# A change to a kernel

A Trainium2 kernel in Tile for eight cores. Each change is traced through the code before it is run; then its result is given, and at the end why.

## The inputs

From the reference program:

~~~python
D_MODEL = 1024
BATCH = 1
SEQ = 512
DEPTH = 2
DEC_BATCH = 1
DEC_SEQ = 256
PAST_LEN = 128
D_MIX = D_MODEL
N_GROUPS = 4
W_GROUP = D_MIX // N_GROUPS
H_A = 4
NOPE_A = 64
ROPE_A = 32
V_A = W_GROUP // H_A
Q_LORA = 192
KV_LORA = 128
H_B = 4
DK_B = 32
DV_B = W_GROUP // H_B
W_C = W_GROUP
H_C = 4
BW_C = W_C // H_C
CONV_W = 4
CONV_PAD_L = CONV_W // 2
LRU_C = 8.0
H_D = 4
KV_H_D = 2
HD_D = W_GROUP // H_D
GRID_W = 64
ROPE_THETA = 500000.0
ROPE_FRAC = 4
MLA_ROPE_THETA = 10000.0
AXIAL_THETA = 10000.0
Q_BLOCK = 128
EPS = 1e-6
IN_SIZES = (Q_LORA, KV_LORA, ROPE_A, W_GROUP,
            H_B * 2 * DK_B, H_B * 2 * DK_B, H_B * DV_B, W_GROUP,
            W_C, W_GROUP,
            H_D * HD_D, KV_H_D * HD_D, KV_H_D * HD_D, W_GROUP)
N_IN = sum(IN_SIZES)
kernel_name = 'hybrid_hymba_encoder_two_groups'
~~~

The reference program's inputs, by name, type and shape, before any split over the cores:

~~~text
x_prompt: bfloat16 [1, 512, 1024]
x_sample: bfloat16 [1, 256, 1024]
c_prompt: bfloat16 [1, 1024]
c_sample: bfloat16 [1, 1024]
ada_w: bfloat16 [2, 1024, 3072]
ada_b: bfloat16 [2, 3072]
norm_g: bfloat16 [2, 1024]
w_in: bfloat16 [2, 1024, 2912]
mla_q_norm: bfloat16 [2, 192]
mla_w_uq: bfloat16 [2, 192, 384]
mla_kv_norm: bfloat16 [2, 128]
mla_w_ukv: bfloat16 [2, 128, 512]
diff_lambda: bfloat16 [2, 4, 32]
diff_subln: bfloat16 [2, 64]
lru_conv_w: bfloat16 [2, 4, 256]
lru_conv_b: bfloat16 [2, 256]
lru_wa: bfloat16 [2, 2, 4, 64, 64]
lru_ba: bfloat16 [2, 2, 256]
lru_wx: bfloat16 [2, 2, 4, 64, 64]
lru_bx: bfloat16 [2, 2, 256]
lru_lambda: bfloat16 [2, 2, 256]
gqa_q_norm: bfloat16 [2, 64]
gqa_k_norm: bfloat16 [2, 64]
w_out: bfloat16 [2, 1024, 1024]
final_norm: bfloat16 [1024]
~~~

## The kernel

This version passes the check below. Parts that the changes do not touch are left out, as marked.

~~~python
import math
import numpy as np
# ... lines 3 to 8 stand in the diff
BF = mybir.dt.bfloat16
F16 = mybir.dt.float16
F32 = mybir.dt.float32
F32R = mybir.dt.float32r
I32 = mybir.dt.int32
RG = [list(range(8))]
EPS = 1e-6
def input_shard_spec():
    a8 = ("core_a", "core_b", "hbm")
    a4 = ("core_a", "core_b")
    return {
        "x_prompt": (None, a8, None),
        "x_sample": (None, a8, None),
        "ada_w": (None, None, a8),
        "ada_b": (None, a8),
        "lru_conv_w": (None, None, a4),
        "lru_conv_b": (None, a4),
        "lru_wa": (None, None, a4, None, "hbm"),
        "lru_wx": (None, None, a4, None, "hbm"),
# ... lines 28 to 35 left out
def _token_tables():
    out = np.zeros((8, 96, 352), np.float32)
    sel = _sel_tab()
    for r in range(8):
# ... lines 40 to 45 left out
        for g, f in enumerate((32 ** -0.5, 1.0)):
            out[r, :, 64 + 8 * g:72 + 8 * g] = np.concatenate([c, c], 1) * f
            out[r, :, 80 + 8 * g:88 + 8 * g] = np.concatenate([-s, s], 1) * f
        cr, sr = _rope_tab(t // 64, 16, 10000.0)
        cc, sc = _rope_tab(t % 64, 16, 10000.0)
        out[r, :, 96:160] = np.concatenate([cr, cr, cc, cc], 1)
        out[r, :, 160:224] = np.concatenate([-sr, sr, -sc, sc], 1)
    return out
def _const_tab():
    c = np.zeros((128, 512), np.float32)
    c[:, 0:128] = np.eye(128)
    c[0:64, 128 + 64:128 + 128] = np.eye(64)
    c[64:96, 128 + 96:128 + 128] = np.eye(32)
    c[64:96, 352:384] = np.eye(32)
    c[96:128, 352:384] = np.eye(32)
    c[:, 384:512] = 1.0
    return c.astype(ml_dtypes.bfloat16)
def _sel_tab():
    s = np.zeros((2, 64, 128), np.float32)
    for h in range(2):
        s[h, :, 0:64] = np.eye(64)
        for o in range(32):
# ... lines 68 to 75 stand in the diff
    def on(self, name):
        return self.t[name]["eng"]
    def add(self, name, eng, dur, deps, fn, alloc=(), uses=(), lat=0.0, rel=0.0, bias=0.0, alt=None):
        assert name not in self.t, name
        bias += self.bias.get(name, 0.0)
        if name in self.swap:
            eng, dur = alt
        self.t[name] = dict(eng=eng, dur=dur, deps=list(deps), fn=fn, alloc=list(alloc), uses=list(uses), lat=lat, rel=rel, bias=bias, alt=alt)
        self.order.append(name)
        return name
    def simulate(self):
        t = self.t
        succ = {n: [] for n in t}
        for n in t:
            for d in set(t[n]["deps"]):
                succ[d].append(n)
        prio = {}
        def hop(a, b):
            if t[a]["eng"] == t[b]["eng"]:
# ... lines 95 to 113 left out
        ready = {n: t[n]["rel"] for n in self.order if not wait[n]}
        now = 0.0
        while ready:
            best = None
            nxt = []
            for n, r in ready.items():
# ... lines 120 to 130 left out
                if r <= now + 1e-9:
                    p = prio[n] + x["bias"]
                    if best is None or p > best[0]:
                        best = (p, n)
                else:
                    nxt.append(r)
# ... lines 137 to 144 left out
            del ready[n]
            starts.append((now, len(starts), n))
            e = now + x["dur"]
            end[n] = e
            eng_free[x["eng"]] = e
            for m in succ[n]:
                wait[m] -= 1
                if not wait[m]:
                    ready[m] = max([t[m]["rel"]] + [end[d] + t[d]["lat"] + hop(d, m) for d in t[m]["deps"]])
            for b in [b for tag, b in x["alloc"]] + x["uses"]:
                left[b].discard(n)
                if not left[b]:
                    free_at[users[b][0]].append(max(end[m] for m in users[b][1]))
        assert len(end) == len(t), [n for n in t if n not in end]
        return starts, end, prio
    def run(self):
        starts, end, prio = self.simulate()
        t = self.t
        last = None
# ... lines 164 to 170 stand in the diff
def kernel(tc, ins, outs):
    nc = tc.nc
    V, S, G, T, Y = nc.vector, nc.scalar, nc.gpsimd, nc.tensor, nc.sync
    tok_d = nc.inline_tensor(_token_tables(), name="toktab")
    con_d = nc.inline_tensor(_const_tab(), name="contab")
    def bc(ap, axis, n):
        u = ap.unsqueeze(axis)
        sh = list(u.shape)
        sh[axis] = n
        return u.to_broadcast(sh)
    with tc.sbuf_pool(name="one", bufs=1) as P1, tc.sbuf_pool(name="wk", bufs=1) as PW, tc.psum_pool(name="ps", bufs=1) as PP, tc.manual_schedule(engines={mybir.EngineType.SP, mybir.EngineType.Pool}):
        NB = {"z": 3, "u": 3, "x": 1, "f": 1}
        def ps(shape, dt=F32, name="pst"):
            if name[0] == "z" or name in ("smaj", "convps", "gateps", "xo"):
                tag = "z"
            elif name in ("latps", "qps", "kvps", "qkps", "vps", "ptps", "xps", "ogp", "vecT", "vec2T", "modps0", "vecN", "yp", "xcp"):
                tag = "u"
            elif name == "warm":
                tag = "f"
# ... lines 190 to 192 left out
        vec = P1.tile([22, 128], BF, name="vec")
        vecn = P1.tile([16, 128], BF, name="vecn")
        vec2 = P1.tile([20, 128], BF, name="vec2")
# ... lines 196 to 200 left out
        xin = P1.tile([96, 1024], BF, name="xin", tag="xin")
        con = P1.tile([128, 512], BF, name="con")
        Y.dma_start(out=vec[0:8], in_=ins["c_prompt"].rearrange("o (k p) -> (o k) p", p=128))
        S.dma_start(out=xin[0:64], in_=ins["x_prompt"][0])
        Y.dma_start(out=vec[8:16], in_=ins["c_sample"].rearrange("o (k p) -> (o k) p", p=128))
        S.dma_start(out=xin[64:96], in_=ins["x_sample"][0])
        Y.dma_start(out=con[:], in_=con_d[:])
        S.dma_start(out=vec[16:22], in_=ins["ada_b"].rearrange("l (k p) -> (l k) p", p=128))
        ada = []
        ada.append(P1.tile([128, 8, 384], BF, name="ada0", tag="ada"))
        Y.dma_start(out=ada[0][:], in_=ins["ada_w"][0].rearrange("(k p) d -> p k d", p=128))
# ... lines 212 to 219 left out
        def load_g(l, names, Q):
            w = ins["w_in"][l].rearrange("(k p) d -> p k d", p=128)
            out = {}
            for name in names:
                width, parts = GR[name]
                t = P1.tile([128, 8, width], BF, name=f"w_{name}_{l}", tag="w_" + name)
# ... lines 226 to 231 left out
        def load_g2():
            t = P1.tile([128, 8, 512], BF, name="w_g2_0", tag="w_g2")
            w = ins["w_in"][0].rearrange("(k p) d -> p k d", p=128)
            WT[0]["g2"] = t
            return [lambda h=h: Y.dma_start(out=t[:, 4 * h:4 * h + 4, :], in_=w[:, 4 * h:4 * h + 4, 608:1120]) for h in range(2)]
        def load_wo(l, Q):
            t = P1.tile([128, 8, 1024], BF, name=f"w_out_{l}", tag="w_out")
            Q.dma_start(out=t[:], in_=ins["w_out"][l].rearrange("(k p) d -> p k d", p=128))
            return t
        WT = [{}, {}]
        S.dma_start(out=vecn[:], in_=ins["norm_g"].rearrange("l (k p) -> (l k) p", p=128))
# ... lines 243 to 246 left out
        wuq = P1.tile([96, 4, 384], BF, name="wuq")
        wukv = P1.tile([128, 2, 512], BF, name="wukv")
        bro = P1.tile([96, 640], BF, name="bro")
        sel = tok[0:64, 224:352]
        gwb = P1.tile([64, 2, 4, 32], BF, name="gwb")
# ... lines 252 to 260 left out
        vecT_ps = ps([128, 22], BF, "vecT")
# ... lines 262 to 265 left out
        cth = P1.tile([128, 16], F32, name="cth")
        S.activation(cth[:], vecT[:, 0:16], AF.Tanh, scale=0.5)
        csl = P1.tile([128, 16], F32, name="csl")
        V.scalar_tensor_tensor(csl[:], cth[:], 1.0, vecT[:, 0:16], op0=ALU.add, op1=ALU.mult)
# ... lines 270 to 275 left out
        xps = ps([128, 8, 96], BF, "xps")
# ... lines 277 to 292 left out
        def mod_add(l, mp):
            mine = P1.tile([128, 3, 2], F32, name=f"modm{l}")
# ... lines 295 to 298 left out
        def mod_ag(l, mine):
            allm = P1.tile([128, 8, 6], F32, name=f"mod{l}")
            MA[l] = allm
            with tc.collective(replica_groups=RG, shared_outs=[allm[:]], sems=1) as cc:
                (r,) = cc.sems
                inc = cc.remote_dma_broadcast_einops(allm[:], mine[:].rearrange("p a b -> p (a b)"), remote_sem=r, repeat="R p f -> S p R f")
                cc.wait_inc(r, inc, acquire=[allm[:]])
# ... lines 306 to 319 left out
        def params_lat():
            vp2 = ps([128, 20], BF, "vec2T")
# ... lines 322 to 333 left out
        def params_d(l):
# ... lines 335 to 339 left out
            for g, (a, b) in enumerate(((0, 4), (4, 6))):
# ... lines 341 to 377 left out
        def a2a(items):
            with tc.collective(replica_groups=RG, shared_outs=[d[:] for d, s, pt in items], sems=len(items)) as cc:
                incs = []
                for i, (d, s, pt) in enumerate(items):
                    incs.append(cc.remote_dma_broadcast_einops(d[:], s[:], remote_sem=cc.sems[i], rearrange=pt))
                for i, (d, s, pt) in enumerate(items):
                    cc.wait_inc(cc.sems[i], incs[i], acquire=[d[:]])
        TR = [(0, 64), (64, 96)]
        LD = {}
        pid = Y.partition_id()
        Y.dma_start(out=tok[:], in_=tok_d[bass.ds(pid, 1)].rearrange("o p f -> (o p) f"))
        Y.dma_start(out=vec2[0:2], in_=ins["mla_kv_norm"][:])
        Y.dma_start(out=vec2[2:6, 0:96], in_=ins["mla_q_norm"].rearrange("l (c p) -> (l c) p", p=96))
        Y.dma_start(out=vec2[6:8, 0:64], in_=ins["lru_ba"].rearrange("l d c -> l (d c)"))
        Y.dma_start(out=vec2[6:8, 64:128], in_=ins["lru_bx"].rearrange("l d c -> l (d c)"))
        Y.dma_start(out=vec2[8:10, 0:64], in_=ins["lru_lambda"].rearrange("l d c -> l (d c)"))
        Y.dma_start(out=vec2[10:18, 0:64], in_=ins["lru_conv_w"].rearrange("l j c -> (l j) c"))
        Y.dma_start(out=vec2[18:20, 0:64], in_=ins["lru_conv_b"][:])
        def load_rest():
# ... lines 397 to 399 left out
            Y.dma_start(out=bro[:, 0:128], in_=ins["gqa_q_norm"].rearrange("l d -> (l d)").partition_broadcast(96))
            Y.dma_start(out=bro[:, 128:256], in_=ins["gqa_k_norm"].rearrange("l d -> (l d)").partition_broadcast(96))
            Y.dma_start(out=bro[:, 256:384], in_=ins["diff_subln"].rearrange("l d -> (l d)").partition_broadcast(96))
            Y.dma_start(out=bro[:, 384:640], in_=ins["diff_lambda"].rearrange("l a b -> (l a b)").partition_broadcast(96))
            Y.dma_start(out=gwb[:, 0], in_=ins["lru_wa"][:, :, 0].rearrange("l d i o -> i (l d) o"))
            Y.dma_start(out=gwb[:, 1], in_=ins["lru_wx"][:, :, 0].rearrange("l d i o -> i (l d) o"))
            WT[0].update(load_g(0, ["g3"], Y))
            Y.dma_start(out=wuq[:], in_=ins["mla_w_uq"].rearrange("l (c p) n -> p (l c) n", p=96))
            Y.dma_start(out=wukv[:], in_=ins["mla_w_ukv"].rearrange("l p n -> p l n"))
            WT[0]["g5"] = P1.tile([128, 8, 512], BF, name="w_g5_0", tag="w_g5")
            Y.dma_start(out=WT[0]["g5"][:, :, 0:256], in_=ins["w_in"][0].rearrange("(k p) d -> p k d", p=128)[:, :, 352:608])
        def load_mid():
            Y.dma_start(out=scr[:], in_=LD["rBv"][0:1, 0, 0:16])
            Y.dma_start(out=WT[0]["g5"][:, :, 256:512], in_=ins["w_in"][0].rearrange("(k p) d -> p k d", p=128)[:, :, 1376:1632])
            ada.append(P1.tile([128, 8, 384], BF, name="ada1", tag="ada"))
            Y.dma_start(out=ada[1][:], in_=ins["ada_w"][1].rearrange("(k p) d -> p k d", p=128))
# ... lines 416 to 419 left out
        fin = {}
# ... lines 421 to 429 left out
        for l in range(2):
            p = PR[l]
            W = WT[l]
            P = Plan({"z": 3, "u": 3, "x": 1, "Psb": 3, "PT": 3}, fill, BIAS[l], SWAP[l])
            B = {}
            PL[0] = P
            add = P.add
            def rel(nm):
                return REL[nm] if l == 0 else 0.0
            def table(name, which, deps):
                return add(name, "ACT", 1.28, deps, lambda: S.preload_act_table_set(which))
            def chain(base, v, shape, tag, deps, dur, out, scale=1.0, uses=()):
                def f0():
                    B[out] = PW.tile(shape, F32, name="rq_y", tag="rqy" + tag)
                    S.activation(B[out][:], v(), AF.Ln, bias=epsb[0:shape[0], :], scale=scale)
                add(f"{base}0", "ACT", dur, deps, f0, uses=uses)
                return add(f"{base}1", "ACT", dur, [f"{base}0"], lambda: S.activation(B[out][:], B[out][:], AF.Exp, scale=-0.5))
            if l == 0:
                def f():
# ... lines 449 to 455 stand in the diff
                add("m0m", "PE", 0.65, [], f, alloc=[("u", "mp0")], rel=1.3)
                def f():
                    B["mine0"] = mod_add(0, B["mp0"])
                add("m0a", "DVE", 0.25, ["m0m"], f, uses=["mp0"], lat=0.05)
                add("m0g", "POOL", 2.6, ["m0a"], lambda: mod_ag(0, B["mine0"]))
                add("ldrest", "SP", 0.5, ["m0g"], load_rest)
                add("m0f", "DVE", 0.16, ["m0g", "vnT"], lambda: mod_fin(0))
            if l == 1:
                fin["x"] = P1.tile([96, 1024], F32, name="xtok")
                fin["gy"] = P1.tile([128, 1536], F32, name="gtok", tag="ada")
                fin["g"] = fin["gy"][0:96, 0:1024]
                for hf_ in range(2):
                    def f1(hf_=hf_):
                        B[f"xtp{hf_}"] = ps([96, 4, 128], F32, "zxt")
                        for d in range(4):
                            T.transpose(B[f"xtp{hf_}"][:, d, :], xT[:, hf_ * 4 + d, :], ident)
                    def f2(hf_=hf_):
                        S.copy(fin["x"][:, hf_ * 512:hf_ * 512 + 512], B[f"xtp{hf_}"][:].rearrange("p a b -> p (a b)"))
                    def f3(hf_=hf_):
                        B[f"gtp{hf_}"] = ps([96, 4, 128], F32, "zgt")
                        for d in range(4):
                            for c, (a, b) in enumerate(TR):
                                T.matmul(B[f"gtp{hf_}"][a:b, d, :], mods[1][2][:, hf_ * 4 + d, c:c + 1].to_broadcast([128, b - a]), ident, start=True, stop=True)
                    def f4(hf_=hf_):
                        S.copy(fin["g"][:, hf_ * 512:hf_ * 512 + 512], B[f"gtp{hf_}"][:].rearrange("p a b -> p (a b)"))
                    add(f"xtp{hf_}", "PE", 0.65, [], f1, alloc=[("z", f"xtp{hf_}")], bias=-20.0, rel=0.9 if hf_ == 0 else 30.0)
                    add(f"xte{hf_}", "ACT", 0.48, [f"xtp{hf_}"], f2, uses=[f"xtp{hf_}"], bias=-20.0)
                    add(f"gtp{hf_}", "PE", 2.5, [], f3, alloc=[("z", f"gtp{hf_}")], bias=-20.0, rel=0.0 if hf_ == 0 else 30.0)
                    add(f"gte{hf_}", "ACT", 0.48, [f"gtp{hf_}"], f4, uses=[f"gtp{hf_}"], bias=-20.0)
            for h in range(2):
# ... lines 486 to 492 stand in the diff
                for k in range(4):
                    T.matmul(B["ssx"][:], ones[:], B[f"sq{h}"][:, k, :], start=(h + k == 0), stop=(h == 1 and k == 3))
            add("ssx0", "PE", 0.7 if l == 0 else 0.35, ["sq0"], lambda: f_ssx(0), alloc=[("x", "ssx")])
            f_ssx = f
            add("ssx1", "PE", 0.7 if l == 0 else 0.35, ["sq1", "ssx0"], lambda: f_ssx(1), uses=["ssx"])
            rs_done = chain("rsx", lambda: B["ssx"][:], [128, 96], "x", ["ssx1"] + (["tabA"] if l == 0 else []), 0.27, "rs", 1.0 / 1024, ["ssx"])
            HH, HL = [None] * 4, [None] * 4
            for c4 in range(4):
                ks = slice(2 * c4, 2 * c4 + 2)
                def f0(c4=c4, ks=ks):
                    t = PW.tile([128, 2, 96], F32, name="xg", tag=f"xg{c4}")
                    B[f"xg{c4}"] = t
                    if l == 0:
                        V.tensor_mul(t[:], xT[:, ks], bc(B["rs"][:], 1, 2))
                    else:
                        for c, (a, b) in enumerate(TR):
                            V.tensor_mul(t[:, :, a:b], xT[:, ks, a:b], bc(mods[l][0][:, ks, c], 2, b - a))
                def f1(c4=c4, ks=ks):
# ... lines 511 to 513 left out
                    if l == 0:
                        for c, (a, b) in enumerate(TR):
# ... lines 516 to 518 left out
                    for c, (a, b) in enumerate(TR):
# ... lines 520 to 526 left out
                add(f"xg{c4}", "DVE", 0.34, [rs_done] if l == 0 else [], f0, rel=0.0 if l == 0 else 0.5)
# ... lines 528 to 537 left out
            def zgroup(key, name, a, b, lo, first, start, stop, prev, pieces=4):
                last = prev
                n = 8 // pieces
                for i in range(pieces):
                    ks = range(i * n, i * n + n)
                    def f(i=i, ks=ks):
                        if first and i == 0:
                            B[key] = zt(name)
                        zmm(B[key], name, a, b, ks, lo=lo, start=start, stop=stop)
                    dep = sorted({f"{'hl' if lo else 'hh'}{k // 2}" for k in ks}) + ([last] if last else [])
                    nm = f"{key}_{a}_{'l' if lo else 'h'}{i}"
# ... lines 549 to 554 left out
                    add(nm, "PE", n * (b - a) * 0.00051, dep, f, alloc=[("z", key)] if first and i == 0 else [], uses=[] if first and i == 0 else [key], rel=rel(name))
                    last = nm
                return last
# ... lines 558 to 565 left out
            def f():
                junk = PW.tile([96, 320], BF, name="junk", tag="junk")
                B["ssl"] = PW.tile([96, 2], F32, name="ssl", tag="ssl")
                S.activation(junk[:, 0:192], B["z1"][:, 0:192], AF.Square, scale=192 ** -0.5, accum_out=B["ssl"][:, 0:1])
                S.activation(junk[:, 192:320], B["z1"][:, 192:320], AF.Square, scale=128 ** -0.5, accum_out=B["ssl"][:, 1:2])
            add("lsq", "ACT", 0.55, [z1d], f, uses=["z1"])
            rld = chain("rsl", lambda: B["ssl"][:], [96, 2], "l", ["lsq"], 0.2, "rl")
            def f():
                B["lat"] = PW.tile([96, 320], F32, name="lat", tag="lat", bufs=1)
                S.activation(B["lat"][:, 0:192], B["z1"][:, 0:192], AF.Copy, scale=B["rl"][:, 0:1])
# ... lines 576 to 579 left out
            def f():
                B["tk"] = PW.tile([96, 32], F32, name="tk", tag="tk")
                B["uk"] = PW.tile([96, 32], F32, name="uk", tag="uk")
                V.tensor_mul(h2(B["tk"][:]), h2(B["z1"][:, 320:352])[:, ::-1, :], h2(tok[:, 32:64]))
                V.tensor_mul(B["uk"][:], B["z1"][:, 320:352], tok[:, 0:32])
                V.tensor_add(sAq[:, 0:4, 160:192], bc(B["uk"][:], 1, 4), bc(B["tk"][:], 1, 4))
            add("kr", "DVE", 0.5, [z1d], f, uses=["z1"], rel=8.0 if l == 0 else 0.0)
            def f():
                lat = B["lat"]
                lt = ps([128, 3, 96], F32, "latps")
                B["lt"] = lt
                T.transpose(lt[0:96, 0, :], lat[:, 0:96], ident[0:96, 0:96])
                T.transpose(lt[0:96, 1, :], lat[:, 96:192], ident[0:96, 0:96])
                T.transpose(lt[:, 2, :], lat[:, 192:320], ident[0:96, 0:96])
                B["lth"] = PW.tile([128, 3, 96], F16, name="lth", tag="lth")
                B["ltl"] = PW.tile([128, 3, 96], F16, name="ltl", tag="ltl")
            add("latT", "PE", 0.35, ["latk"], f, alloc=[("u", "lt")])
            if l == 0:
                def f():
                    B["v2"] = params_lat()
                add("plat", "DVE", 0.5, [], f, alloc=[("u", "v2T")], rel=7.0)
# ... lines 601 to 608 left out
            def f():
                B["qp"] = ps([96, 512], F32, "qps")
                for i, lx in enumerate((B["lth"], B["ltl"])):
                    for c in range(2):
                        T.matmul(B["qp"][:, 0:384], lx[0:96, c, :], wuq[:, 2 * l + c, :], start=(i + c == 0), stop=(i + c == 2))
            add("uq", "PE", 0.85, ["ltl0", "ltl1"], f, alloc=[("u", "qp")])
            def f():
                B["kvp"] = ps([96, 512], F32, "kvps")
                for i, lx in enumerate((B["lth"], B["ltl"])):
                    T.matmul(B["kvp"][:], lx[:, 2, :], wukv[:, l, :], start=(i == 0), stop=(i == 1))
            add("ukv", "PE", 0.53, ["ltl2"], f, alloc=[("u", "kvp")])
            def zv():
                return B["z2"][:].rearrange("p (m d) -> p m d", d=32)
            def f():
                B["tB"] = PW.tile([96, 2, 8, 8], F32, name="tB", tag="tB")
                B["uB"] = PW.tile([96, 2, 8, 8], F32, name="uB", tag="uB")
                B["qkB"] = PW.tile([96, 16, 32], F32, name="qkB", tag="qkB")
                for g in range(2):
                    V.tensor_mul(B["tB"][:, g].rearrange("p m (h i) -> p m h i", h=2), zv()[:, g * 8:g * 8 + 8, 0:8].rearrange("p m (h i) -> p m h i", h=2)[:, :, ::-1, :], bc(h2(tok[:, 80 + 8 * g:88 + 8 * g]), 1, 8))
                V.tensor_mul(B["uB"][:], zv()[:, :, 0:8].rearrange("p (g m) d -> p g m d", g=2), bc(tok[:, 64:80].rearrange("p (g d) -> p g d", g=2), 2, 8))
            add("ropB", "DVE", 0.48, [z2d], f, uses=["z2"], rel=8.0 if l == 0 else 0.0)
            add("addB", "DVE", 0.2, ["ropB"], lambda: V.tensor_add(B["qkB"][:, :, 0:8], B["uB"][:].rearrange("p g m d -> p (g m) d"), B["tB"][:].rearrange("p g m d -> p (g m) d")))
            def f():
                S.activation(B["qkB"][:, 0:8, 8:32], zv()[:, 0:8, 8:32], AF.Copy, scale=32 ** -0.5)
                S.copy(B["qkB"][:, 8:16, 8:32], zv()[:, 8:16, 8:32])
# ... lines 634 to 642 left out
            add("xcB", "DVE", 0.6, [z4d], lambda: cp("xcB", sv[:, :, :, 64:128], bc(B["z4"][:, 256:512].rearrange("p (h d) -> p h d", h=4), 2, 2)), uses=["z4"], alt=("ACT", 0.48))
            rBq = PW.tile([96, 8, 192], F16, name="rBq", tag="rBq", bufs=1)
            rBv = PW.tile([96, 8, 128], F16, name="rBv", tag="rBv", bufs=1)
            add("a2aB", "POOL", 2.2, ["loB", "hi2B", "vB", "xcB"], lambda: a2a([(rBv, sBv, "R p S f -> S p R f"), (rBq, sBq, "R p S f -> S p R f")]))
# ... lines 647 to 650 left out
            def f():
                B["tA"] = PW.tile([96, 4, 32], F32, name="tA", tag="tA")
                B["uA"] = PW.tile([96, 4, 32], F32, name="uA", tag="uA")
                V.tensor_mul(B["tA"][:].rearrange("p n (h i) -> p n h i", h=2), q4()[:, :, 64:96].rearrange("p n (h i) -> p n h i", h=2)[:, :, ::-1, :], bc(h2(tok[:, 32:64]), 1, 4))
                V.tensor_mul(B["uA"][:], q4()[:, :, 64:96], bc(tok[:, 0:32], 1, 4))
            add("ropA", "DVE", 0.4, ["uq"], f, uses=["qp"])
            add("addA", "DVE", 0.2, ["ropA"], lambda: V.tensor_add(sAq[:, 0:4, 64:96], B["uA"][:], B["tA"][:]))
            add("qnA", "ACT", 0.26, ["ropA"], lambda: cp("qnA", sAq[:, 0:4, 0:64], q4()[:, :, 0:64]), uses=["qp"], alt=("DVE", 0.34))
            def f():
                S.copy(sAq[:, 0:4, 96:160], k4()[:, :, 0:64])
                S.copy(sAv[:, 0:4, :], k4()[:, :, 64:128])
            add("kvA", "ACT", 0.53, ["ukv"], f, uses=["kvp"])
# ... lines 663 to 665 left out
            if l == 0:
                add("pd0", "DVE", 1.43, [], lambda: params_d(0), rel=11.5)
# ... lines 668 to 670 left out
            def f():
                B["sqd"] = PW.tile([96, 6, 64], F32, name="sqd", tag="sqd")
                S.activation(B["sqd"][:], zd(), AF.Square, scale=0.125)
            add("sqd", "ACT", 0.37, [e], f, uses=["z3"])
            def f():
                B["vd"] = PW.tile([96, 6], F32, name="vd", tag="vd")
                V.tensor_reduce(B["vd"][:], B["sqd"][:], axis=AX.X, op=ALU.add)
            add("vd", "DVE", 0.47, ["sqd"], f)
            rdd = chain("rsd", lambda: B["vd"][:], [96, 6], "d", ["vd"], 0.2, "rd")
            def f():
                B["uD"] = PW.tile([96, 6, 64], F32, name="uD", tag="uD")
                V.tensor_mul(B["uD"][:], zd(), p["DC"][:])
            add("uD", "DVE", 0.47, ["sqd"] + e2, f, uses=["z3"])
            def hv(t, ax):
                return t[:, :, ax * 32:ax * 32 + 32].rearrange("p n (h i) -> p n h i", h=2)
            def f():
                B["tD"] = PW.tile([96, 6, 64], F32, name="tD", tag="tD")
                for ax in range(2):
                    V.tensor_mul(hv(B["tD"], ax), hv(zd(), ax)[:, :, ::-1, :], hv(p["DS"], ax))
            add("tD", "DVE", 0.54, ["sqd"] + e2, f, uses=["z3"])
            add("addD", "DVE", 0.47, ["uD", "tD"], lambda: tt("addD").tensor_add(B["uD"][:], B["uD"][:], B["tD"][:]), alt=("POOL", 0.98))
            add("qD", "DVE", 0.34, ["addD", rdd], lambda: V.tensor_mul(sAq[:, 4:8, 0:64], B["uD"][:, 0:4], bc(B["rd"][:, 0:4], 2, 64)))
            add("kD", "DVE", 0.34, ["addD", rdd], lambda: V.tensor_mul(sAq[:, 4:8, 96:160].rearrange("p (g r) d -> p g r d", r=2), bc(B["uD"][:, 4:6], 2, 2), bc(bc(B["rd"][:, 4:6], 2, 2), 3, 64)))
# ... lines 694 to 697 left out
            add("a2aA", "POOL", 2.6, ["kr", "addA", "qnA", "kvA", "qD", "kD", "vD"], lambda: a2a([(rAq, sAq, "R p S f -> S p R f"), (rAv, sAv, "R p S f -> S p R f")]))
            if l == 0:
                add("ldmid", "SP", 0.5, ["a2aB"], load_mid, lat=4.9)
                add("ldg5", "SP", 0.1, ["a2aB"], lambda: None, lat=3.3)
                add("ldg6", "SP", 0.1, ["ldmid"], lambda: None, lat=3.0)
                def f():
                    sp = P1.tile([64, 2], F32, name="sp")
                    B["sp"] = sp
                    S.activation(sp[:], B["v2"][0:64, 8:10], AF.Abs)
                    S.activation(sp[:], sp[:], AF.Exp, scale=-1.0)
                    S.activation(sp[:], sp[:], AF.Ln, bias=1.0)
                add("softplus", "ACT", 0.6, ["plat"], f)
                def f():
                    B["ns"] = P1.tile([64, 2], F32, name="ns")
                    B["sp4"] = P1.tile([64, 2], F32, name="sp4")
                    mx = PW.tile([64, 2], F32, name="spm", tag="spm")
                    V.tensor_scalar(mx[:], B["v2"][0:64, 8:10], -1.0, 0.0, op0=ALU.mult, op1=ALU.max)
                    V.tensor_add(B["sp"][:], B["sp"][:], mx[:])
                    V.tensor_scalar_mul(B["ns"][:], B["sp"][:], -4.0)
                    B["ns2"] = P1.tile([64, 2], F32, name="ns2")
                    V.tensor_scalar_mul(B["ns2"][:], B["sp"][:], -8.0)
                    V.tensor_scalar_mul(B["sp4"][:], B["sp"][:], 4.0)
                    for i in range(2):
                        PR[i]["ns"] = B["ns"][:, i:i + 1]
                        PR[i]["ns2"] = B["ns2"][:, i:i + 1]
                        PR[i]["sp4"] = B["sp4"][:, i:i + 1]
                add("sps", "DVE", 0.45, ["softplus"], f)
                for i in range(2):
                    add(f"prc{i}", "DVE", 1.15, ["plat"], lambda i=i: params_conv(i, B["v2"]), alloc=[("x", f"cb{i}")], rel=11.5)
                    add(f"prl{i}", "DVE", 0.5, [], lambda i=i: params_lam(i), rel=11.5)
                    add(f"pre{i}", "ACT", 0.1, [f"prl{i}", "softplus"], lambda i=i: params_lam2(i))
                    add(f"prn{i}", "DVE", 0.13, [f"pre{i}"], lambda i=i: params_lam3(i))
                add("pd1", "DVE", 1.43, [], lambda: params_d(1), rel=11.5)
# ... lines 731 to 735 left out
            for nm, o0 in (("g5", 0), ("g6", 512)):
                last = zgroup("z" + nm, nm, 0, 512, False, True, True, True, None)
# ... lines 738 to 742 left out
                add("th" + nm, "ACT", 0.48, [last, "tab0"], f1, uses=["z" + nm])
# ... lines 744 to 775 left out
            for i in range(2):
                for g in range(2):
# ... lines 778 to 796 left out
                    add(f"tpA{i}{g}", "PE", 0.39, ["a2aA"] + ([f"tpA{i}0"] if g else []), f1, alloc=[("u", f"tpA{i}{g}")])
                    add(f"hiA{i}{g}", "ACT", 0.37, [f"tpA{i}{g}"], f2, uses=[f"tpA{i}{g}"])
                    add(f"loA{i}{g}", "DVE", 0.47, [f"hiA{i}{g}"], f3, uses=[f"tpA{i}{g}"])
            prep_v("A", rAv, "ACT", "a2aA")
            def geo(j):
                return (0, 64, 4, 0) if j < 4 else (64, 96, 2, 4)
            def attention(m, pairs, qkdeps):
# ... lines 804 to 806 left out
                for j in range(6):
                    a, b, nch, c0 = geo(j)
                    nq = 8 * (b - a)
                    def fS(j=j, a=a, b=b, nq=nq):
# ... lines 811 to 813 left out
                        for i, (q_, k_) in enumerate(pr_):
# ... lines 815 to 817 left out
                    def fE(j=j, nq=nq):
                        B[f"P{m}{j}"] = PW.tile([128, 512], F16, name="P" + m, tag="Psb", bufs=3)
                        S.activation(B[f"P{m}{j}"][:, 0:nq], B[f"S{m}{j}"][:, 0:nq], AF.Exp, bias=B["nm" + m][:, j:j + 1], accum_out=B["sm" + m][:, j:j + 1])
# ... lines 821 to 840 left out
                def f():
                    B["rec" + m] = PW.tile([128, 6], F32, name=f"rec{m}", tag=f"rec{m}")
                    V.reciprocal(B["rec" + m][:], B["sm" + m][:])
                add("rec" + m, "DVE", 0.1, [f"E{m}{j}" for j in range(6)], f)
                add("fin" + m, "DVE", 0.47, ["rec" + m, f"V{m}5"], lambda: V.tensor_mul(B["o" + m][:], B["op" + m][:], bc(B["rec" + m][:], 2, 64)), uses=["op" + m])
                B["rO" + m] = PW.tile([96, 8, 64], F16, name="rO" + m, tag="rO" + m, bufs=1)
                add("back" + m, "POOL", 1.3, ["fin" + m], lambda: a2a([(B["rO" + m], B["o" + m], "R (S a) j f -> S (j a) R f")]))
            attention("B", lambda: [(B["qkBT0"], B["qkBT1"])], ["evB0", "evB1"])
            attention("A", lambda: [(B["Ah0"], B["Ah1"]), (B["Al0"], B["Ah1"]), (B["Ah0"], B["Al1"])], [f"loA{i}{g}" for i in range(2) for g in range(2)])
            hi = slice(64, 128)
            def f():
                B["xcT"] = PW.tile([64, 776], F32R, name="xcT", tag="xcT", bufs=1)
                for a, b in ((0, 2), (514, 518), (774, 776)):
                    G.memset(B["xcT"][:, a:b].bitcast(F32), 0.0)
            add("xc0", "POOL", 0.1, [], f)
            def f():
                B["xcp"] = ps([64, 8, 96], F16, "xcp")
                for r in range(8):
                    T.transpose(B["xcp"][:, r, :], rBv[:, r, 64:128], idh[0:96, 0:96])
            add("xcp", "PE", 0.5, ["a2aB"], f, alloc=[("u", "xcp")])
            add("xce0", "ACT", 0.48, ["xcp", "xc0"], lambda: S.copy(B["xcT"][:, 2:514].rearrange("p (r t) -> p r t", r=8), B["xcp"][:, :, 0:64]), uses=["xcp"])
            add("xce1", "ACT", 0.26, ["xcp", "xc0"], lambda: S.copy(B["xcT"][:, 518:774].rearrange("p (r t) -> p r t", r=8), B["xcp"][:, :, 64:96]), uses=["xcp"])
# ... lines 863 to 871 left out
            for i, (o, n, off) in enumerate(((0, 512, 0), (512, 256, 516))):
# ... lines 873 to 876 left out
                def f2(i=i, o=o, n=n):
                    S.activation(X2[:, o:o + n], B[f"cp{i}"][:, 0:n], AF.Identity, bias=p["convb"][:])
# ... lines 879 to 881 left out
                def f4(i=i, o=o, n=n):
                    S.activation(TT[:, o:o + n], B[f"gp{i}"][:, 0:n], AF.Tanh, bias=p["gb"], scale=0.5)
# ... lines 884 to 888 left out
            table("tab0", "exp_and_others", [rld, rdd])
            spd = ["sps"] if l == 0 else []
            add("cH", "ACT", 0.92, ["ct0", "ct1"] + spd, lambda: S.activation(Hc[hi], TT[0:64], AF.Exp, scale=p["ns"], bias=p["ns"]))
            add("cth", "ACT", 0.92, ["ct0", "ct1"] + spd, lambda: S.activation(thc[hi], TT[0:64], AF.Tanh, scale=p["sp4"], bias=p["sp4"]))
            def f():
                G.tensor_mul(ix[hi], TT[hi], X2[hi].bitcast(F32))
                G.tensor_add(ix[hi], ix[hi], X2[hi].bitcast(F32))
            add("cix", "POOL", 3.5, ["ct0", "ct1"], f)
            add("csq", "ACT", 0.92, ["ct0", "ct1"] + spd, lambda: S.activation(va[hi], TT[0:64], AF.Exp, scale=p["ns2"], bias=p["ns2"]))
            add("cva", "DVE", 0.87, ["csq", "cth"], lambda: V.scalar_tensor_tensor(va[hi], va[hi], 1.0, thc[hi], op0=ALU.add, op1=ALU.mult))
            def f():
                for q0, cc_ in ((64, (0, 512)), (96, (511, 767))):
                    for c in cc_:
                        G.memset(Hc[q0:q0 + 32, c:c + 1], 0.0)
            add("cz", "POOL", 0.15, ["cH"], f)
            table("tab6", "natural_log_exp_and_others", ["ct0", "ct1", "cth", "thg5", "thg6"])
            add("csl", "ACT", 0.73, ["cva", "tab6"], lambda: S.activation(va[hi], va[hi], AF.Ln, bias=epsc[hi, :], scale=0.25))
            add("csr", "ACT", 0.73, ["csl"], lambda: S.activation(va[hi], va[hi], AF.Exp, scale=0.5))
            add("cmu", "DVE", 0.87, ["csr", "cix"], lambda: tt("cmu").tensor_mul(ix[hi], ix[hi], va[hi]), alt=("POOL", 1.76))
            add("sc0", "DVE", 1.65, ["cmu", "cz"], lambda: V.tensor_tensor_scan(hs[64:96], Hc[64:96], ix[64:96], 0.0, ALU.mult, ALU.add))
            add("sc1", "DVE", 1.65, ["cmu", "cz"], lambda: V.tensor_tensor_scan(hs[96:128, ::-1], Hc[96:128, ::-1], ix[96:128, ::-1], 0.0, ALU.mult, ALU.add))
            def f():
                B["hp"] = ps([64, 2, 8, 32], F32, "hp")
                for r in range(8):
                    T.matmul(B["hp"][:, 0, r, :], hs[hi, r * 64:r * 64 + 64], hsum[hi], start=True, stop=True)
                for r in range(8):
                    T.matmul(B["hp"][0:32, 1, r, :], hs[hi, 512 + r * 32:512 + r * 32 + 32], hsum[hi], start=True, stop=True)
            add("hp", "PE", 0.6, ["sc0", "sc1"], f, alloc=[("x", "hp")])
            def f():
                S.copy(oc[0:64], B["hp"][:, 0])
                S.copy(oc[64:96], B["hp"][0:32, 1])
            add("oc", "ACT", 0.55, ["hp"], f, uses=["hp"])
            add("backC", "POOL", 1.2, ["oc"], lambda: a2a([(rC, oc, "R p S f -> S p R f")]))
            og = PW.tile([96, 1024], F16, name="og", tag="og", bufs=1)
            ogv = og[:].rearrange("p (h d) -> p h d", d=64)
            def f():
                B["dB"] = PW.tile([96, 4, 64], F32, name="dB", tag="dB")
                V.scalar_tensor_tensor(B["dB"][:], B["rOB"][:, 1::2], p["nlam"][:], B["rOB"][:, 0::2], op0=ALU.mult, op1=ALU.add)
            add("dB", "DVE", 0.4, ["backB"] + plam, f)
            def f():
                B["sqB"] = PW.tile([96, 4, 64], F32, name="sqB", tag="sqB")
                S.activation(B["sqB"][:], B["dB"][:], AF.Square, scale=0.125)
            add("sqB", "ACT", 0.31, ["dB"], f)
            def f():
                B["vB"] = PW.tile([96, 4], F32, name="vB", tag="vB")
                V.tensor_reduce(B["vB"][:], B["sqB"][:], axis=AX.X, op=ALU.add)
# ... lines 935 to 942 left out
            for nm, ks, dep in (("1", (2, 3, 4, 5), ["ogB", "ogC"]), ("2", (0, 1, 6, 7), ["ogA", "ogD"])):
                def f1(ks=ks, nm=nm):
                    B["gp" + nm + "o"] = ps([128, 4, 96], F16, "ogp")
                    for i, k in enumerate(ks):
# ... lines 947 to 952 left out
                for hf_ in range(2):
                    def f3(hf_=hf_, ks=ks, nm=nm):
                        if nm == "1":
                            B[f"xp{hf_}"] = ps([128, 4, 96] if l == 0 else [96, 512], F32, "xo")
                        xp = B[f"xp{hf_}"]
                        if l == 1:
                            for i, k in enumerate(ks):
                                T.matmul(xp[:], B["ogT" + nm][:, i, :], W["wo"][:, k, hf_ * 512:hf_ * 512 + 512], start=(nm == "1" and i == 0), stop=(nm == "2" and i == 3))
                            return
                        for d in range(4):
                            dc = hf_ * 4 + d
                            for i, k in enumerate(ks):
                                T.matmul(xp[:, d, :], W["wo"][:, k, dc * 128:(dc + 1) * 128], B["ogT" + nm][:, i, :], start=(nm == "1" and d == 0 and i == 0), stop=(nm == "2" and d == 3 and i == 3))
                    add(f"pj{nm}{hf_}", "PE", 0.85 if l == 0 else 1.05, ["ogT" + nm] + wod + ([f"pj1{hf_}"] if nm == "2" else []) + (["fin" + "A"] if nm == "1" else []), f3, alloc=[("z", f"xp{hf_}")] if nm == "1" else [], uses=[f"xp{hf_}"] if nm == "2" else [])
            if l == 0:
                for hf_ in range(2):
                    def f(hf_=hf_):
                        xp = B[f"xp{hf_}"]
                        gate = mods[l][2]
                        tmp = PW.tile([128, 4, 96], F32, name="xtmp", tag=f"sqx{hf_}")
                        for c, (a, b) in enumerate(TR):
                            V.tensor_mul(tmp[:, :, a:b], xp[:, :, a:b], bc(gate[:, hf_ * 4:hf_ * 4 + 4, c], 2, b - a))
                        V.tensor_add(xT[:, hf_ * 4:hf_ * 4 + 4, :], xT[:, hf_ * 4:hf_ * 4 + 4, :], tmp[:])
                    add(f"xup{hf_}", "DVE", 1.1, [f"pj2{hf_}"], f, uses=[f"xp{hf_}"])
            else:
                fin["v"] = PW.tile([96, 2], F32, name="vfin", tag="ssl")
                for hf_ in range(2):
                    sl = slice(hf_ * 512, hf_ * 512 + 512)
                    def f1(hf_=hf_, sl=sl):
                        V.tensor_mul(fin["g"][:, sl], B[f"xp{hf_}"][:], fin["g"][:, sl])
                    def f2(sl=sl, hf_=hf_):
                        tt(f"xu_{hf_}").tensor_add(fin["x"][:, sl], fin["x"][:, sl], fin["g"][:, sl])
                    def f3(hf_=hf_, sl=sl):
                        S.activation(fin["g"][:, sl], fin["x"][:, sl], AF.Square, scale=1.0 / 32, accum_out=fin["v"][:, hf_:hf_ + 1])
                    add(f"xg_{hf_}", "DVE", 0.6, [f"pj2{hf_}", f"gte{hf_}"], f1, uses=[f"xp{hf_}"])
                    add(f"xu_{hf_}", "DVE", 0.6, [f"xg_{hf_}", f"xte{hf_}"], f2, alt=("POOL", 1.2))
                    add(f"xs_{hf_}", "ACT", 0.6, [f"xu_{hf_}"], f3)
                def f():
                    fin["w"] = PW.tile([96, 1], F32, name="wfin", tag="wfin")
                    V.tensor_add(fin["w"][:], fin["v"][:, 0:1], fin["v"][:, 1:2])
                add("xv", "DVE", 0.1, ["xs_0", "xs_1"], f, lat=0.05)
                fd = chain("xr", lambda: fin["w"][:], [96, 1], "f", ["xv"], 0.2, "rf")
                fin["y"] = fin["gy"][0:96, 1024:1536].bitcast(BF)
                for hf_ in range(2):
                    def f(hf_=hf_):
                        sl = slice(hf_ * 512, hf_ * 512 + 512)
                        V.scalar_tensor_tensor(fin["y"][:, sl], fin["x"][:, sl], B["rf"][:], fin["n"][:, sl], op0=ALU.mult, op1=ALU.mult)
                    add(f"xy_{hf_}", "DVE", 0.66, [fd], f)
            if l == 0:
                def f():
                    B["mp"] = mod_mm(1)
                add("modm", "PE", 1.2, ["ldmid"], f, alloc=[("x", "modps")])
                def f():
                    B["mine"] = mod_add(1, B["mp"])
                add("moda", "DVE", 0.2, ["modm"], f, uses=["modps"])
                add("modg", "POOL", 1.3, ["moda"], lambda: mod_ag(1, B["mine"]))
                add("ldwo", "SP", 0.5, ["modg"], load_wo0, lat=8.0)
                add("modf", "DVE", 0.2, ["modg", "backA"], lambda: mod_fin(1))
            with tc.manual_schedule(engines={mybir.EngineType.PE, mybir.EngineType.DVE, mybir.EngineType.Activation}):
                P.run()
            if l == 0:
                WT[1].update(load_g(1, ["g1", "g2"], Y))
                Y.dma_start(out=scr[:], in_=B["rOB"][0:1, 0, 0:16])
                WT[1].update(load_g(1, ["g4"], Y))
                Y.dma_start(out=scr[:], in_=B["rOA"][0:1, 0, 0:16])
                WT[1].update(load_g(1, ["g3", "g5", "g6"], Y))
                WT[1]["wo"] = load_wo(1, Y)
                fin["n"] = P1.tile([96, 1024], BF, name="fnb", tag="xin")
# ... lines 1021 to 1034 stand in the diff
~~~

## The check

Each version is built for the chip and then run in the instruction-level simulator with its race detector on. The run must end, and the outputs must be finite and agree with the reference within bounds. A version can fail by a data race, a semaphore race, a deadlock, NaN or inf, wrong values, a read of memory that it has not written, or a refusal by the build. The simulator fills memory that was never written with NaN and refuses most reads of bytes that still belong to an earlier tile. Tile gives a tile its slot at its first write; tiles of one tag take their slots in the order in which the code first writes them, while other ready work may be reordered; a deadlock over slots is found when the kernel is built.

## Change 1, to the kernel above

~~~diff
--- before.py
+++ after.py
@@ -3,6 +3,7 @@
 import ml_dtypes
 import concourse.bass as bass
 from concourse import mybir
+from concourse.libnrt import PhysicalAddress, get_dma_mask_from_physical, logical_to_physical_core_id
 AF = mybir.ActivationFunctionType
 ALU = mybir.AluOpType
 AX = mybir.AxisListType
@@ -68,8 +69,73 @@
             s[h, h * 32 + o, 64 + o] = 1
             s[h, h * 32 + o, 96 + o] = 1
     return s
-BIAS = [{}, {}]
-SWAP = [(), ()]
+BIAS = [{'EA0': 19,
+  'EB1': -44.4,
+  'EB5': 19.9,
+  'MA3': 5,
+  'MA4': -0.7,
+  'MB4': -11,
+  'PA0': 0.3,
+  'SB0': 16.7,
+  'SB3': 16.0,
+  'TB3': -12,
+  'TB5': 6.0,
+  'cH': -35.7,
+  'cth': -7.5,
+  'cv0': -4.3,
+  'cz': 7.3,
+  'evB1': -17,
+  'finB': 3.7,
+  'hf3': -18,
+  'lth1': -14.0,
+  'modf': -14.7,
+  'modm': -48.0,
+  'prc1': -3,
+  'tD': -10.6,
+  'tpA00': 23.6,
+  'ukv': -10.0,
+  'vpsB': -9.0,
+  'xce1': 8.4,
+  'xcp': 5,
+  'z1_0_l3': -9,
+  'z3_0_h1': -19.4,
+  'z4_0_h0': -7.3,
+  'zg5_0_h1': -39.1,
+  'zg6_0_h1': -8},
+ {'MB2': -46.6,
+  'PB2': -16.3,
+  'SA2': -18.0,
+  'SA5': -11.6,
+  'SB0': 9.7,
+  'TB4': -12.7,
+  'csq': 17.3,
+  'cth': 11.0,
+  'cx1': 4.7,
+  'hf2': -6.7,
+  'hiA11': -13.6,
+  'hp': -9.6,
+  'kvA': 5.3,
+  'loA10': -8,
+  'lth2': -23.0,
+  'ltl0': -22.3,
+  'pj10': -1,
+  'recB': -8.7,
+  'tD': -3.7,
+  'tpA00': 3.8,
+  'tpA01': 36.1,
+  'tpB0': -12.7,
+  'uD': -1,
+  'vpsA': -4.6,
+  'xcp': 0.3,
+  'z1_0_h0': -5.0,
+  'z2_0_h1': -17.2,
+  'z3_0_h3': -19.3,
+  'z3_0_l2': -1.7,
+  'z3_384_h0': 11.7,
+  'z4_0_h1': -15.3,
+  'zg5_0_h0': -19.1,
+  'zg6_0_h0': -23.5}]
+SWAP = [('PA1', 'PA2', 'PA4', 'PB2', 'PB3', 'PB4', 'addD', 'ogT1', 'qnA', 'vtA', 'xcB'), ('PA4', 'PB2', 'PB3', 'PB5', 'addD', 'qnA', 'vtA', 'xcB')]
 class Plan:
     def __init__(self, caps, fill=None, bias={}, swap=()):
         self.t, self.caps, self.order, self.fill, self.bias, self.swap = {}, dict(caps), [], fill, bias, swap
@@ -164,7 +230,7 @@
         for s0, _, n in starts:
             if t[n]["eng"] == "PE":
                 if last is not None:
-                    for _ in range(int((s0 - last - 0.05) / 0.36)):
+                    for _ in range(int((s0 - last - 0.05) / 0.45)):
                         self.fill()
                 last = end[n]
             t[n]["fn"]()
@@ -449,7 +515,7 @@
                     t = ps([128, 16], BF, "vecN")
                     T.transpose(t[:], vecn[:], idb[0:16, 0:16])
                     V.tensor_copy(vecN[:], t[:])
-                add("tabA", "ACT", 0.0, [], lambda: S.preload_act_table_set("natural_log_exp_and_others"), bias=100.0)
+                table("tabA", "natural_log_exp_and_others", ["sq1"])
                 add("vnT", "DVE", 0.3, [], f, alloc=[("u", "vnT")], rel=2.2)
                 def f():
                     B["mp0"] = mod_mm(0)
@@ -486,7 +552,7 @@
                 def f(h=h):
                     B[f"sq{h}"] = PW.tile([128, 4, 96], F32R, name="sqx", tag=f"sqx{h}")
                     S.activation(B[f"sq{h}"][:], xT[:, 4 * h:4 * h + 4], AF.Square)
-                add(f"sq{h}", "ACT", 0.41, ["tabA"] if l == 0 else [], f)
+                add(f"sq{h}", "ACT", 0.41, [], f)
             def f(h):
                 if h == 0:
                     B["ssx"] = ps([128, 96], F32, "ssx")
@@ -1021,14 +1087,15 @@
                 Y.dma_start(out=fin["n"][:], in_=ins["final_norm"][:].partition_broadcast(96))
         gat = P1.tile([128, 8, 1024], BF, name="gat", tag="w_out")[0:96]
         yo = fin["y"]
-        with tc.collective(replica_groups=RG, shared_outs=[gat], sems=2) as cc:
-            incs = []
-            for h in range(2):
-                sl = slice(h * 512, h * 512 + 512)
-                incs.append(cc.remote_dma_broadcast_einops(gat[:, :, sl], yo[:, sl], remote_sem=cc.sems[h], repeat="R p f -> S p R f"))
-            for h in range(2):
-                cc.wait_inc(cc.sems[h], incs[h], acquire=[gat[:, :, h * 512:h * 512 + 512]])
-        for h in range(2):
-            sl = slice(h * 512, h * 512 + 512)
-            Y.dma_start(out=outs[0][0].rearrange("(r p) f -> p r f", p=64)[:, :, sl], in_=gat[0:64, :, sl])
-            S.dma_start(out=outs[1][0].rearrange("(r p) f -> p r f", p=32)[:, :, sl], in_=gat[64:96, :, sl])
+        with tc.collective(replica_groups=RG, shared_outs=[gat], sems=1) as cc:
+            (recv,) = cc.sems
+            for arm in tc.SwitchCoreId([mybir.EngineType.Pool], n=128):
+                me = arm.logical % 8
+                phys = [logical_to_physical_core_id(arm.logical - me + r, arm.node_id_4) for r in range(8)]
+                dst = PhysicalAddress.from_phys(phys[0])
+                masks = [get_dma_mask_from_physical(p_, phys[0]) for p_ in phys]
+                cc.remote_dma(gat[:, me, :], yo, remote_sem=recv, pid=dst.pnc, routing_id=dst.rid, dma_engine_mask=masks[me])
+                if me == 0:
+                    cc.wait_inc(recv, sum(bin(m_).count("1") for m_ in masks), acquire=[gat])
+        Y.dma_start(out=outs[0][0].rearrange("(r p) f -> p r f", p=64), in_=gat[0:64])
+        S.dma_start(out=outs[1][0].rearrange("(r p) f -> p r f", p=32), in_=gat[64:96])
~~~

### Trace

1. The diff, in order.
   - It adds an import of `PhysicalAddress`, `get_dma_mask_from_physical` and `logical_to_physical_core_id`.
   - `BIAS` and `SWAP` get values for both layers, which changes start order and some engines.
   - The warm filler divisor goes from 0.36 to 0.45, so fewer `fill` calls on the `f` bank.
   - `tabA` gets duration 1.28 and dep `sq1`, and loses its bias of 100.
   - `sq0` and `sq1` lose the dep on `tabA`.
   - The last collective goes from 2 semaphores and a broadcast to 1 semaphore and a `remote_dma` per Pool arm; the output DMAs go from four to two. Buffers: `gat` (tag `w_out`), `yo`, `recv`.

2. `tabA`. Is the name `sq1` used before it exists? `add` only stores `list(deps)`. `succ[d]` is filled in `simulate`, after every `add`, so a late `sq1` is found. Is there a cycle? The order is sq1 → tabA → rsx0, and `rs_done` carries `["ssx1"] + ["tabA"]`. `sq1` itself now has no deps. No cycle.

3. Does `Square` lack a table before `tabA`? Earlier, `S.activation(cth[:], ..., AF.Tanh)` has already needed a set. The Trainium skill says that the compiler back end puts a load before every activation that needs one. `Ln` in `rsx0` comes after `tabA`. Values are unaffected.

4. `SWAP`. With `if name in self.swap: eng, dur = alt`, an `alt` of None would fail the unpacking. `addD` has `alt=("POOL", 0.98)`, `qnA` has `("DVE", 0.34)`, `xcB` has `("ACT", 0.48)`. The adds for `PA*`, `PB*`, `ogT1` and `vtA` are left out, so their alternatives cannot be checked.

5. Are the moved operands legal? `addD` on Pool adds `uD` and `tD`, both `PW` tiles in SBUF, so the ban on GpSimd touching PSUM is not met. `xcB` on ACT reads `z4` in PSUM and writes SBUF. `qnA` on DVE reads `qp` in PSUM as its only PSUM tensor. All three are legal.

6. `BIAS`. Can a bias put a reader before its writer? The bias enters only `p = prio[n] + x["bias"]`, used among tasks already in `ready`; a task gets there when `wait[m]` reaches 0. The order stays topological for the declared deps. In layer 0, `cH` at -35.7 is delayed, yet `cz` still needs it and `sc0` still needs `cz`.
   PSUM: NB is 3 + 3 + 1 + 1 = 8 banks, unchanged. `alloc` and `uses` still return a slot only when `left[b]` is empty. Part of the selection loop is unprinted, but the diff does not alter it.

7. Filler. A gap of 3.65 gives int(3.6 / 0.36) = 10 fills before and int(3.6 / 0.45) = 8 after. A negative count makes an empty range. No value depends on it.

8. The last collective, shapes. `fin["y"]` is `gy[0:96, 1024:1536].bitcast(BF)`: 512 fp32 words become 1024 bf16, so `yo` is [96, 1024]. `gat[:, me, :]` is [96, 1024]. These match, and `me` runs 0..7, inside the axis of 8.

9. Destination, by hand.
   - Core 0: `me` = 0, `phys` lists cores 0..7, `dst` comes from `phys[0]`. It sends `yo` to slot 0 of core 0's `gat`.
   - Core 3: `me` = 3, `arm.logical - me + 0` = 0, so `dst` is again core 0; it sends to slot 3 of core 0.
   - Core 7: likewise, slot 7 of core 0.

   All eight rows meet in core 0 only. No arm names `phys[1]` to `phys[7]` as a destination.

10. Semaphore. `wait_inc(recv, sum(bin(m_).count("1") for m_ in masks))` expects one increment per masked engine from each of eight senders. The sender mask `masks[me]` comes from the same list, so the eight sums agree if each engine in the mask posts one. The Trainium skill says that each participating engine posts +1 after its data, and that on SWDGE all 16 do; it does not say how a restricted mask counts remotely. The printed lines do not contradict the total. One `recv` is shared by eight sends, but the wait is for the whole total, so no partial count can meet it.

11. Could a peer overwrite core 0's `w_out` weights while its last `pj2` matmuls still read them? `gat` takes tag `w_out`, in a pool with one buffer, and is declared in `shared_outs=[gat]`, as the old gather did with the same tile. Slot readiness before a peer writes is the collective's task here. Nothing in the change removes that declaration.

12. Now the consumers. `Y.dma_start(out=outs[0][0]..., in_=gat[0:64])` and `S.dma_start(out=outs[1][0]..., in_=gat[64:96])` stand outside the arms and run on all eight cores.
    Core 0 has `acquire=[gat]` after the full count. Core 3 goes through its arm, where `if me == 0` is false: no wait, and nothing sent to its own `gat`. It then reads `gat[0:64]`, 64 x 8 x 1024 elements. Who wrote them? Not core 3's own `remote_dma`, whose destination is core 0, and not a peer, by step 9.
    The previous writer of that slot is `w_out_1`, from `load_wo(1, Y)`. Its shape [128, 8, 1024] BF is the same as `gat`'s, so it covers every byte.

13. Is there another write of `gat` on cores 1 to 7? The removed block had `remote_dma_broadcast_einops(gat[:, :, sl], ..., repeat="R p f -> S p R f")`, which filled every receiver, and two `wait_inc` calls on every core. Both went. The printed end of the kernel holds no other write. So seven cores read a tile whose bytes still hold the `w_out_1` weights. Even if that read were let through, those cores' outputs would be weights. Whether the check looks at cores other than 0 is not printed, but the refusal of a stale read does not depend on which output is compared.

14. Is there a race or hang besides? On cores 1 to 7 no remote write arrives in `gat`, so nothing collides with the output reads. Their `recv` stays 0 and nobody waits on it. Neither fault is visible.

15. Weighing. The schedule changes hold on the printed lines. What remains is step 12: on every schedule, cores 1 to 7 read `gat` with neither a local nor a remote write into it, over the slot of `w_out_1`. The likely first failure is that refused read, with wrong values second. A pass remains possible if only core 0 is judged and the collective's declaration of `gat` as a shared output satisfies the simulator on the others.

Verdict before the run: it reads memory that it has not written, or goes out of bounds (chance of passing: 40 in 100).

### Result

The version read memory that it had not written, or went out of bounds.

~~~text
concourse.bass_interp.WorkerFailure: Worker process crashed during simulation: 3 (exit code 1), 4 (exit code 1), 5 (exit code 1), 6 (exit code 1), 7 (exit code 1), 8 (exit code 1)
Worker 3 raised RuntimeError: Attempt to read data for sbuf tensor gat_1886 (id: 305) accessed memory that's potentially conflicting with
- w_out_1_1145 (line 304, id: 195)
(The other workers' errors are in this exception's `raised`, and on stderr.)
~~~

## Trying a fix

Steps 9, 12 and 13 found this: worker 3 reads `gat_1886` (id 305) over `w_out_1_1145` (line 304, id 195). Six crashed workers are listed; the others' errors are not printed. Every core's output DMAs need eight written slots; the patch lets each core receive and wait.

~~~diff
--- before.py
+++ after.py
@@ -1093,9 +1093,9 @@
                 me = arm.logical % 8
                 phys = [logical_to_physical_core_id(arm.logical - me + r, arm.node_id_4) for r in range(8)]
-                dst = PhysicalAddress.from_phys(phys[0])
-                masks = [get_dma_mask_from_physical(p_, phys[0]) for p_ in phys]
-                cc.remote_dma(gat[:, me, :], yo, remote_sem=recv, pid=dst.pnc, routing_id=dst.rid, dma_engine_mask=masks[me])
-                if me == 0:
-                    cc.wait_inc(recv, sum(bin(m_).count("1") for m_ in masks), acquire=[gat])
+                for q in range(8):
+                    dst = PhysicalAddress.from_phys(phys[q])
+                    cc.remote_dma(gat[:, me, :], yo, remote_sem=recv, pid=dst.pnc, routing_id=dst.rid, dma_engine_mask=get_dma_mask_from_physical(phys[me], phys[q]))
+                masks = [get_dma_mask_from_physical(p_, phys[me]) for p_ in phys]
+                cc.wait_inc(recv, sum(bin(m_).count("1") for m_ in masks), acquire=[gat])
         Y.dma_start(out=outs[0][0].rearrange("(r p) f -> p r f", p=64), in_=gat[0:64])
         S.dma_start(out=outs[1][0].rearrange("(r p) f -> p r f", p=32), in_=gat[64:96])
~~~

Each core now sends its slot to all eight, and each waits for the masked engines of all eight senders before its output DMAs read `gat`. The single semaphore, the addressed sends and the two output DMAs stay. The new risks are eight sends per arm, masks for destinations other than core 0 and their counts. A fault in the new schedule could also have been hidden. A pass is more likely than not. Chance of passing: 70 in 100.

The patched version passed the check.

The run confirms that sends to all eight cores, with an announced count on each, cure the refused read (not run on a chip). It gives up the gather to core 0 alone, the aim of that hunk; the one semaphore, the masked sends and the two output DMAs stay. Keeping the output DMAs on core 0 alone, so that the other cores read nothing, was not tried.

## Why change 1 failed

The deciding rule comes from the check as stated: most reads of bytes that still belong to an earlier tile are refused, the output DMAs' reads here among them, whichever core makes them. Before the change the broadcast wrote all of `gat` on every core, and every core announced its counts.

On a chip (not run) the refused read would return the old weights without error, and core 0 would get the proper result.

The trace in hindsight. The forecast was right. Steps 9, 12 and 13 decided it.

Step 12, "`if me == 0` is false: no wait", is false: the reads stand after the join and wait for the largest count over the arms. Step 14, "`recv` stays 0 and nobody waits on it", is false for the same reason: the join pads it to core 0's total.

Step 10's total rested on how masked engines count; step 4's swaps and step 6's selection loop rested on left-out lines. The patched version keeps the form of the mask sum and the swaps, so nothing there fails the check. Step 15's pass on the strength of core 0 alone did not come about: the read was refused regardless. Which cores' outputs are compared stays open, since the patched version fills all eight.

To carry over. When a gather to all cores becomes a send to one core, check that every core which still executes the read after the join has a write into that buffer; padding of the count in the other arms supplies no data.
